# A change to a kernel

A Trainium2 kernel in Tile for eight cores. Each change is traced through the code before it is run; then its result is given, and at the end why.

## The inputs

From the reference program:

~~~python
D_MODEL = 1024
BATCH = 1
SEQ = 2048
DEPTH = 1
CTX_LEN = 256
GRID_W = 64
MIX_W = 2 * D_MODEL
SSD_W = MIX_W // 2
HY_W = MIX_W - SSD_W
SSD_HEADDIM = 64
SSD_HEADS = SSD_W // SSD_HEADDIM
SSD_GROUPS = 2
SSD_STATE = 128
SSD_CONV = 3
CHUNK = 128
HY_CONV = 3
HY_EMB = 33
HY_BANDS = (HY_EMB - 1) // 2
HY_FILT_W = 64
HY_TARGET = 1e-2
HY_FAST_PCT = 0.3
HY_SLOW_PCT = 1.5
HY_MIN_DECAY = math.log(HY_TARGET) / HY_SLOW_PCT
HY_MAX_DECAY = math.log(HY_TARGET) / HY_FAST_PCT
EPS = 1e-6
XBC_W = SSD_W + 2 * SSD_GROUPS * SSD_STATE
COL_ZS = 0
COL_XBC = COL_ZS + SSD_W
COL_DT = COL_XBC + XBC_W
COL_ZH = COL_DT + 2 * SSD_HEADS
COL_HY = COL_ZH + HY_W
IN_W = COL_HY + 3 * HY_W
kernel_name = 'hymba_ssd_hyena_prefix_dit'
~~~

The reference program's inputs, by name, type and shape, before any split over the cores:

~~~text
x: bfloat16 [1, 2048, 1024]
c: bfloat16 [1, 1024]
ctx: bfloat16 [1, 256, 1024]
c_ctx: bfloat16 [1024]
norm_w: bfloat16 [1, 1024]
ada_w: bfloat16 [1, 1024, 3072]
ada_b: bfloat16 [1, 3072]
w_in: bfloat16 [1, 1024, 6688]
ssd_conv_w: bfloat16 [1, 3, 1536]
ssd_conv_b: bfloat16 [1, 1536]
dt_bias: bfloat16 [1, 2, 16]
a_log: bfloat16 [1, 2, 16]
d_skip: bfloat16 [1, 2, 16]
hy_conv_w: bfloat16 [1, 3, 3072]
hy_conv_b: bfloat16 [1, 3072]
filt_w1: bfloat16 [1, 33, 64]
filt_b1: bfloat16 [1, 64]
filt_w2: bfloat16 [1, 64, 64]
filt_b2: bfloat16 [1, 64]
filt_w3: bfloat16 [1, 64, 64]
filt_b3: bfloat16 [1, 64]
filt_w4: bfloat16 [1, 64, 2048]
filt_freq: bfloat16 [1, 64]
hy_bias: bfloat16 [1, 1024]
gnorm_w: bfloat16 [1, 2048]
w_out: bfloat16 [1, 2048, 1024]
final_norm_w: bfloat16 [1024]
~~~

## The kernel

This version passes the check below. Parts that the changes do not touch are left out, as marked.

~~~python
import math
import numpy as np
import concourse.bass as bass
from concourse import mybir
import concourse.tile as tile
from concourse.libnrt import CoreAddress, logical_to_physical_core_id, get_dma_mask_from_physical
BF = mybir.dt.bfloat16
F32 = mybir.dt.float32
AF = mybir.ActivationFunctionType
OP = mybir.AluOpType
ALL = [list(range(8))]
EPS = 1e-6
W8 = ("core_a", "core_b", "hbm")
C_ZS, C_XBC, C_DT, C_ZH, C_HY = 0, 1024, 2560, 2592, 3616
def input_shard_spec():
    return {
        "x": (None, W8, None),
        "ctx": (None, W8, None),
        "ada_w": (None, None, W8),
        "ada_b": (None, W8),
        "dt_bias": (None, None, W8),
        "a_log": (None, None, W8),
        "d_skip": (None, None, W8),
        "hy_bias": (None, W8),
    }
def fft_consts():
# ... lines 27 to 32 left out
    for b in range(32):
        q[:, b, 0] = np.cos(2 * np.pi * n1 * b / 64)
        q[:, b, 1] = -np.sin(2 * np.pi * n1 * b / 64) if b else np.cos(np.pi * n1)
    for m in range(4):
        F1[m, :, :, :, m] = q
# ... lines 38 to 49 left out
    R = np.zeros((128, 64))
    I = np.zeros((128, 64))
# ... lines 52 to 67 left out
    for b in range(32):
        G1[0, b] = (2 if b else 1) * np.cos(2 * np.pi * n1 * b / 64) / 4096
        G1[1, b] = (-2 * np.sin(2 * np.pi * n1 * b / 64) if b else np.cos(np.pi * n1)) / 4096
    G = np.zeros((2, 64, 2, 32))
    for m in range(2):
        G[m, :, m, :] = G1.reshape(64, 32)
    G = G.reshape(2, 64, 2, 8, 2, 2).transpose(0, 1, 4, 2, 3, 5)
    return (F1.reshape(128, 256), Mu.reshape(128, -1), Mi.reshape(128, -1),
            sp.reshape(128, -1), G.reshape(128, 64))
def perm_positions():
    j, m, n1 = np.meshgrid(np.arange(16), np.arange(4), np.arange(32), indexing="ij")
    return (64 * n1 + 4 * j + m).reshape(-1)
def kernel(tc, ins, outs):
    nc = tc.nc
    out = outs[0]
    V, A, P, T = nc.vector, nc.scalar, nc.gpsimd, nc.tensor
# ... lines 84 to 87 left out
    F1, Mu, Mi, sp, G = fft_consts()
    L = 2048
# ... lines 90 to 106 left out
    d_F1 = nc.inline_tensor(F1.astype(bfn), name="cF1")
# ... lines 108 to 118 left out
    with ExitStack() as es:
        cp = es.enter_context(tc.sbuf_pool(name="cp", bufs=1))
        xp = es.enter_context(tc.sbuf_pool(name="xp", bufs=1))
        wk = es.enter_context(tc.sbuf_pool(name="wk", bufs=2))
        pp = es.enter_context(tc.psum_pool(name="pp", bufs=1))
        share = dict(win="A", x0="A", sdf="BC", zz="hpv", stt="BC", of0="hpv", of1="BC", nm="cF1", yg1_0="xdt", yg1_1="G", x1="D", ys="D", y2_1="F",
                     yh="E", o1_1="E", cl="E", cvb="H", xn="F", u="F", yg0_0="F", yg0_1="junk", h3g="G", xcg="G", XTu="G", y2_0="G", xs="I",
                     w_bc="xdt", bc_in="hpv", w_dta="xsc", dl="BCc", cnn="junk", xdc="junk", cn="BC", ada_w="hpv", gb="src0", fnw="src1", craw="feat", gath0="H", gath1="cM")
        def sb(shape, dt, name):
            return cp.tile(shape, dt, name=name, tag=share.get(name, name))
        def wt(shape, dt, tag, bufs=2):
            return wk.tile(shape, dt, name=tag, tag=tag, bufs=bufs)
        def ps(tag, shape=(128, 512), dt=F32, bufs=None):
            if tag == "yT":
                return pp.tile(list(shape), dt, name="yT", tag="yT", bufs=2)
            return pp.tile(list(shape), dt, name=tag, tag="ps", bufs=6)
        SY, AC, PO = nc.sync, nc.scalar, nc.gpsimd
        class gated:
            def __init__(self, on):
                self.on = on
            def __enter__(self):
                state["gate"] = self.on
            def __exit__(self, *a):
                state["gate"] = None
        state = {"gate": None}
        sync_dma = SY.dma_start
        def ld(**kw):
            i = sync_dma(**kw)
            if state["gate"] is not None:
                a, b = (getattr(q, "ins", q) for q in (i, state["gate"]))
                tc.add_manual_dep(a, b.name, mybir.DependencyInfo(mybir.DependencyClass.Sync, mybir.DependencyReason.SCHED_ONLY), reason="gate")
            return i
# ... lines 151 to 160 left out
        mk = sb([128, 5, 128], BF, "mk")
        ident = mk[:, 4, :]
        ngt = sb([128, 17], F32, "ngt")
        dl = sb([128, 128], F32, "dl")
# ... lines 165 to 188 left out
        cF1 = sb([128, 256], BF, "cF1")
# ... lines 190 to 199 left out
        def ldw(name, col, eng):
            w = cp.tile([128, 8, 128], BF, name=name, tag="w", bufs=4)
            ld(out=w[:], in_=w_in[:, :, bass.ds(pid * 128 + col, 128)])
            return w
        w_dt = sb([128, 8, 2, 2], BF, "w_dt")
        w_dta = sb([128, 8, 32], BF, "w_dta")
        def f32(src, shape, name):
            o = sb(shape, F32, name)
            V.tensor_copy(o[:], src[:])
            return o
        neghalf = sb([128, 2], F32, "neghalf")
        V.memset(neghalf[:], -0.5)
        def rsqrt_mean(dst, ssum, n, np_=128):
            w = ssum.shape[-1]
            V.tensor_scalar(dst, ssum, 1.0 / n, EPS, OP.mult, OP.add)
            P.tensor_tensor(dst, dst, neghalf[0:np_, 0:w], OP.pow)
# ... lines 216 to 227 left out
        xg0 = xp.tile([128, 8, 8, 160], BF, name="xg0", offset=0)
        xg1 = xp.tile([128, 8, 8, 128], BF, name="xg1", offset=20480)
        sc1 = sb([64, 1], F32, "sc1")
        sc2 = sb([64, 3], F32, "sc2")
        MAGIC = 1.5 * 2.0 ** 23
        h3 = sb([64, 256], BF, "h3")
        h3g = sb([64, 8, 256], BF, "h3g")
        win = sb([128, 16, 128], BF, "win")
        ENG = mybir.EngineType
        with tc.manual_schedule(engines={ENG.DVE, ENG.Activation}):
# ... lines 238 to 243 left out
            ad_i = V.tensor_tensor(ad[:], adps[:, 0:6].rearrange("p (i j) -> p i j", i=3), adab[:].unsqueeze(2).broadcast_to([128, 3, 2]), OP.add)
            with tc.collective(replica_groups=ALL, shared_outs=[adg[:]], sems=1) as cc:
                inc = cc.remote_dma_broadcast_einops(adg[:], ad[:].rearrange("p i j -> p (i j)"), remote_sem=cc.sems[0], repeat="R p f -> S p R f")
                cc.wait_inc(cc.sems[0], inc, acquire=[adg[:]])
            adv = adg[:].rearrange("p r (i j) -> p (r i) j", i=3)
            with gated(ad_i):
                ld(out=w_bc[:], in_=w_in[:, :, C_XBC + 1024:C_XBC + 1536])
                for i in range(4):
# ... lines 252 to 263 left out
            def window(a, b):
                for j in range(a, b):
                    A.activation(win[:, j, :], dl[:], AF.Exp, scale=ngt[:, j:j + 1])
            window(0, 4)
            rsqrt_mean(rx[:], ss[:], 1024)
# ... lines 269 to 271 left out
            V.tensor_scalar(cn[:], cl[:], rc[:], None, OP.mult)
            tpc = ps("tp", (128, 8, 32), BF)
            tps = []
            tps.extend([ps("tp", (128, 4, 128), BF) for _ in range(2)] for _ in range(2))
            def turn(t2):
                for kk in range(8):
                    T.transpose(tps[t2][kk // 4][:, kk % 4, :], xn[:, t2, 128 * kk:128 * kk + 128], ident)
            turn(0)
            for kk in range(8):
                T.transpose(tpc[:, kk, :], cn[:, 128 * kk:128 * kk + 128], mk[0:32, 4, 0:32])
            V.scalar_tensor_tensor(asc[:], adv[:, 8:16, :], 1.0, nw[:].unsqueeze(2).broadcast_to([128, 8, 2]), OP.add, OP.mult)
            def modulate(dst, src, kk, eng):
                if eng is V:
                    return V.tensor_scalar(dst, src, asc[:, kk, 0:1], adv[:, kk, 0:1], OP.mult, OP.add)
                return A.activation(dst, src, AF.Identity, scale=asc[:, kk, 0:1], bias=adv[:, kk, 0:1])
            ctm = wt([128, 8, 32], F32, "t1")
            for q in range(4):
                modulate(src0[:, q, 32:160], tps[0][0][:, q, :], q, V)
                modulate(src0[:, 4 + q, 32:160], tps[0][1][:, q, :], 4 + q, A)
            V.tensor_tensor(ctm[:], tpc[:], asc[:, :, 1:2].broadcast_to([128, 8, 32]), OP.mult)
            last_src0 = V.tensor_tensor(src0[:, :, 0:32], ctm[:], adv[:, 0:8, 1:2].broadcast_to([128, 8, 32]), OP.add)
            with gated(last_src0):
                w_xs = ldw("w_xs", C_XBC, SY)
                ld(out=fw4[:], in_=w4r[:, :, bass.ds(pid * 128, 128)])
            window(4, 10)
            V.tensor_scalar(xn[:, 1, :], xl[:, 1, :], rx[:, 1:2], None, OP.mult)
            turn(1)
            fw1f = f32(fw1, [33, 64], "fw1f")
            fbf = f32(fb, [64, 4], "fbf")
            V.tensor_scalar(sc1[:], fbf[:, 3:4], 1.0 / (2 * math.pi), None, OP.mult)
            V.tensor_scalar(sc2[:], fbf[:, 0:3], sc1[:], None, OP.mult)
            fw23f = f32(fw23, [64, 2, 64], "fw23f")
            state["cur"] = feat
            for q in range(4):
                last_src = modulate(src1[:, q, :], tps[1][0][:, q, :], q, V)
                modulate(src1[:, 4 + q, :], tps[1][1][:, q, :], 4 + q, A)
            window(10, 12)
            def layer(l):
                zp = ps("mm", (64, 256))
                T.matmul(zp[:], fw1f[:] if l == 0 else fw23f[:, l - 1, :], (state["cur"])[:], start=True, stop=True)
                yv = wt([64, 256], F32, "t1")
                rv = wt([64, 256], F32, "t2")
                V.tensor_scalar(yv[:], zp[:], sc1[:], sc2[:, l:l + 1], OP.mult, OP.add)
                V.tensor_scalar(rv[:], yv[:], MAGIC, MAGIC, OP.add, OP.subtract)
                V.tensor_tensor(yv[:], yv[:], rv[:], OP.subtract)
                hn = h3 if l == 2 else wt([64, 256], F32, "E")
                A.activation(hn[:], yv[:], AF.Sin, scale=6.283185)
                state["cur"] = hn
        with tc.collective(replica_groups=ALL, shared_outs=[xg0[:], xg1[:]], sems=2) as cc:
            inc = cc.remote_dma_broadcast_einops(xg0[:].rearrange("p r k t -> p r (k t)"), src0[:].rearrange("p k t -> p (k t)"), remote_sem=cc.sems[0], repeat="R p f -> S p R f")
            inc1 = cc.remote_dma_broadcast_einops(xg1[:].rearrange("p r k t -> p r (k t)"), src1[:].rearrange("p k t -> p (k t)"), remote_sem=cc.sems[1], repeat="R p f -> S p R f")
            cc.wait_inc(cc.sems[0], inc, acquire=[xg0[:]])
            cc.wait_inc(cc.sems[1], inc1, acquire=[xg1[:]])
        with gated(last_src):
            ld(out=skp[:], in_=ins["hy_bias"][0:1, :])
            ld(out=dtb[:], in_=ins["dt_bias"][:].broadcast_to([128, 2, 2]))
            ld(out=alg[:], in_=ins["a_log"][:].broadcast_to([128, 2, 2]))
            ld(out=cF1[:], in_=d_F1[:, :])
            ld(out=csp[:].rearrange("p a b -> p (a b)"), in_=d_sp[:, :])
            for d in range(2):
                ld(out=w_dt[:, :, d, :], in_=w_in[:, :, bass.ds(pid * 2 + C_DT + 16 * d, 2)])
            for h in range(2):
                ld(out=dsk[64 * h:64 * h + 64, :], in_=ins["d_skip"][:, :, h].broadcast_to([64, 2]))
            ld(out=gw[:], in_=ins["gnorm_w"][0].rearrange("(i c) -> c i", i=2)[bass.ds(pid * 128, 128), :])
        h3v = h3g[:].rearrange("p r (a b) -> p (r a) b", a=2)
        bc_in32 = sb([128, 8, 300], F32, "bc_in")
        bc_in = bc_in32[:].bitcast(BF)
        bc32 = sb([128, 8, 300], F32, "bc")
        bc = bc32[:].bitcast(BF)
        xcg = sb([128, 8, 256], BF, "xcg")
        ones = sb([128, 128], BF, "ones")
        V.memset(ones[:], 1.0)
        fw4sd = sb([64, 2, 128], BF, "fw4sd")
        dgc = sb([128, 4, 3, 128], BF, "dgc")
        with tc.issue_after(last_src.ins):
            bcwf = f32(bcw, [128, 4, 4], "bcwf")
        hcwf = sb([128, 3, 3], F32, "hcwf")
        hcbf = sb([128, 3], F32, "hcbf")
        scwf = sb([128, 3], F32, "scwf")
        scbf = sb([128, 1], F32, "scbf")
        def flat(ap):
            return ap.rearrange("p a b -> p (a b)")
        hold = {}
        def g_bc():
            cvs = []
            cvb = sb([128, 4, 4, 64], F32, "cvb")
            def fin(i):
                A.activation(bc_in[:, 4 * (i % 2), 256 * (i // 2):256 * (i // 2) + 256], flat(cvs[i]), AF.Silu)
            for i in range(4):
                g, isc = i % 2, i // 2
                o = ps("mm", (128, 288))
                for kk in range(8):
                    T.matmul(o[:, 0:160], w_bc[:, kk, 128 * i:128 * i + 128], src0[:, kk, :], start=kk == 0, stop=kk == 7)
                for kk in range(8):
                    T.matmul(o[:, 160:288], w_bc[:, kk, 128 * i:128 * i + 128], src1[:, kk, :], start=kk == 0, stop=kk == 7)
                cv = cvb[:, i]
                cvs.append(cv)
                pv = o[:, 32:288].rearrange("p (r t) -> p r t", t=64)
                A.activation(cv, pv, AF.Identity, bias=bcwf[:, i, 3:4], scale=bcwf[:, i, 1:2])
                V.scalar_tensor_tensor(cv[:, :, 1:64], pv[:, :, 0:63], bcwf[:, i, 0:1], cv[:, :, 1:64], OP.mult, OP.add)
                hold["cv"] = V.scalar_tensor_tensor(cv[:, :, 0:63], pv[:, :, 1:64], bcwf[:, i, 2:3], cv[:, :, 0:63], OP.mult, OP.add)
                V.tensor_copy(bc_in[:, 4 * g, 512 + 32 * isc:544 + 32 * isc], o[:, 0:32])
                with tc.issue_after(last_src.ins):
                    V.tensor_copy(bc_in[:, 4 * g, 576 + 4 * isc:580 + 4 * isc], bcw[:, i, :])
                if i < 2:
                    window(12 + 2 * i, 14 + 2 * i)
                if i in (1, 2):
                    layer(i - 1)
                yield
            with tc.issue_after(hold["cv"].ins):
                V.tensor_copy(hcwf[:], hcw[:])
                V.tensor_copy(hcbf[:], hcb[:])
                V.tensor_copy(scwf[:], scw[:])
                V.tensor_copy(scbf[:], scb[:])
                for q in range(4):
                    for t3 in range(3):
                        V.tensor_scalar(dgc[:, q, t3, :], ident, scwf[:, t3:t3 + 1] if q == 0 else hcwf[:, q - 1, t3:t3 + 1], None, OP.mult)
            od = ps("mm", (128, 2, 32))
            for t2 in range(2):
                for kk in range(8):
                    l = src1[:, kk, :] if t2 else src0[:, kk, 32:160]
                    T.matmul(od[:, t2, :], l, w_dta[:, kk, :], start=kk == 0, stop=kk == 7)
                V.tensor_copy(bc_in32[:, :, 292 + 4 * t2:296 + 4 * t2].rearrange("p s (d h) -> p s d h", d=2),
                              od[:, t2, :].rearrange("p (d s h) -> p s d h", d=2, h=2))
            for i in range(4):
                fin(i)
            layer(2)
            with tc.collective(replica_groups=ALL, shared_outs=[h3g[:]], sems=1, stream="f") as cc:
                inc2 = cc.remote_dma_broadcast_einops(h3g[:], h3[:], remote_sem=cc.sems[0], repeat="R p f -> S p R f")
                cc.wait_inc(cc.sems[0], inc2, acquire=[h3g[:]])
            seen = sb([1, 2], BF, "seen")
            xc_i = P.tensor_copy(seen[:], xg0[0:1, 0, 0, 0:2])
            for g in range(2):
                with tc.issue_after((xc_i if g else last_src).ins):
                    hold["last_bc"] = V.tensor_copy(bc_in[:, 4 * g + 1:4 * g + 4, 0:584], bc_in[:, 4 * g, 0:584].unsqueeze(1).broadcast_to([128, 3, 584]))
            with tc.collective(replica_groups=ALL, shared_outs=[bc32[:]], sems=1, stream="b") as cc:
                inc = cc.remote_dma_broadcast_einops(bc32[:], bc_in32[:], remote_sem=cc.sems[0], rearrange="R p S f -> S p R f")
                cc.wait_inc(cc.sems[0], inc, acquire=[bc32[:]])
            yield
        def Bc(ch):
            return bc[:, ch // 2, 128 * (ch % 2):128 * (ch % 2) + 128]
        def Cc(ch):
            return bc[:, ch // 2, 256 + 128 * (ch % 2):384 + 128 * (ch % 2)]
        HH = sb([128, 2, 32, 128], BF, "H")
        Hr, Hi = HH[:, 0], HH[:, 1]
        def g_fwd(XT, res):
            As = wt([128, 32, 2, 64], BF, "big8", bufs=2)
            Asv = As[:].rearrange("p b r (j m) -> p j (b r) m", j=16)
            for j2 in range(8):
                o = ps("mm", (128, 2, 256))
                for jj in range(2):
                    T.matmul(o[:, jj, :], XT[:, 2 * j2 + jj, :], cF1[:], start=True, stop=True)
                src = o[:].rearrange("p j (q m) -> p j q m", m=4)
                if j2 % 2:
                    A.activation(Asv[:, 2 * j2:2 * j2 + 2], src, AF.Copy)
                else:
                    V.tensor_copy(Asv[:, 2 * j2:2 * j2 + 2], src)
                if j2 % 2:
                    yield
            A2 = wt([128, 32, 128], BF, "big8", bufs=2)
            for b8 in range(4):
                o = ps("tp", (128, 8, 128), BF)
                for b in range(8):
                    T.transpose(o[:, b, :], As[:, 8 * b8 + b].rearrange("p r n -> p (r n)"), ident)
                V.tensor_copy(A2[:, 8 * b8:8 * b8 + 8, :], o[:])
                yield
            res.append(A2)
        def g_filt():
            sdf = sb([128, 2, 16, 128], BF, "sdf")
            sf, df = sdf[:, 0], sdf[:, 1]
            for j2 in range(8):
                hp = ps("mm", (128, 2, 2, 128))
                for jj in range(2):
                    T.matmul(flat(hp[:, jj]), h3v[:, 2 * j2 + jj, :], flat(fw4sd[:]), start=True, stop=True)
                V.tensor_tensor(sdf[:, :, 2 * j2:2 * j2 + 2, :].rearrange("p u j c -> p j u c"), hp[:],
                                win[:, 2 * j2:2 * j2 + 2, :].unsqueeze(2).broadcast_to([128, 2, 2, 128]), OP.mult)
                if j2 == 0:
                    h0 = ps("mm", (1, 128))
                    T.matmul(h0[:], h3v[:, 0, 0:1], fw4[:, 0, :], start=True, stop=True)
                    V.tensor_tensor(sf[0:1, 0, :], h0[:], skp[:], OP.add)
                    V.tensor_copy(df[0:1, 0, :], h0[:])
                if j2 % 2:
                    yield
            for XT, H, which in ((sf, Hr, 0), (df, Hi, 1)):
                res = []
                yield from g_fwd(XT, res)
                A2 = res[0]
                for b4 in range(8):
                    o = ps("mm", (128, 4, 128))
                    for bb in range(4):
                        b = 4 * b4 + bb
                        if b == 0:
                            T.matmul(o[:, bb, :], csp[:, which, :], A2[:, b, :], start=True, stop=True)
                            continue
                        T.matmul(o[0:64, bb, :], cMu[:, b, 64 * which:64 * which + 64], A2[:, b, :], start=True, stop=True)
                    if b4 == 0:
                        A.activation(H[:, 0, :], o[:, 0, :], AF.Copy, scale=1.0 - 2 * which)
                    lo = 0 if b4 else 1
                    if which == 0 or b4 % 2 == 0:
                        V.tensor_scalar(H[0:64, 4 * b4 + lo:4 * b4 + 4, :], o[0:64, lo:4], 1.0 - 2 * which, None, OP.mult)
                    else:
                        A.activation(H[0:64, 4 * b4:4 * b4 + 4, :], o[0:64], AF.Copy, scale=1.0 - 2 * which)
                    if b4 % 4 == 3:
                        lo = 1 if b4 == 3 else 16
                        SY.dma_start(out=H[64:128, lo:4 * b4 + 4, :], in_=H[0:64, lo:4 * b4 + 4, :])
                    if b4 % 2:
                        yield
        def proj(w, c, rh):
            o = ps("mm", (128, 512))
            for kk in range(8):
                if c == 0:
                    rhs = xg0[:, 4 * rh:4 * rh + 4, kk, 32:160]
                else:
                    rhs = xg1[:, 4 * rh:4 * rh + 4, kk, :]
                T.matmul(o[:], w[:, kk, :], rhs, start=kk == 0, stop=kk == 7)
            return o
        def tview(tl, c, rh):
            return tl[:, 1024 * c + 512 * rh:1024 * c + 512 * rh + 512]
        def g_conv(w, q, fin):
            pend = None
            def conv(c, rh, yb):
                o2 = ps("mm", (128, 8, 64))
                T.matmul(o2[:], dgc[:, q, 1, :], yb[:], start=True, stop=False, skip_group_check=True)
                T.matmul(o2[:, :, 1:64], dgc[:, q, 0, :], yb[:, :, 0:63], start=False, stop=False, skip_group_check=True)
                T.matmul(o2[:, :, 0:63], dgc[:, q, 2, :], yb[:, :, 1:64], start=False, stop=True, skip_group_check=True)
                fin(c, rh, flat(o2[:]))
            for c in range(2):
                for rh in range(2):
                    o = proj(w, c, rh)
                    yb = wt([128, 8, 64], BF, "yb", bufs=3)
                    A.activation(flat(yb[:]), o[:], AF.Copy)
                    if pend:
                        conv(*pend)
                    pend = (c, rh, yb)
                    yield
            conv(*pend)
            yield
        def g_gate(w, dst):
            for c in range(2):
                for rh in range(2):
                    o = proj(w, c, rh)
                    A.activation(tview(dst, c, rh), o[:], AF.Silu)
                    yield
        def tok(tl, ch):
            off = 1024 * (ch % 2) + 128 * (ch // 2)
            return tl[:, off:off + 128]
        xs = sb([128, 2048], BF, "xs")
        xsc = sb([128, 256], BF, "xsc")
        BCc = sb([128, 2, 256], BF, "BCc")
        craw = sb([128, 2, 256], BF, "craw")
        cpar = sb([128, 2, 4], F32, "cpar")
        dt = sb([128, 18, 4], F32, "dt")
        dn = sb([128, 18, 4], F32, "dn")
        aneg = sb([128, 4], F32, "aneg")
        abf = sb([128, 18, 4], BF, "abf")
        te = sb([128, 18, 4], F32, "te")
        ee = sb([128, 18, 4], F32, "ee")
        dec = sb([128, 18, 4], F32, "dec")
        eev = ee[:].rearrange("p c (d h) -> p c d h", d=2)
        gwf = sb([128, 2], F32, "gwf")
        dsum = sb([128, 1], F32, "dsum")
        def g_dt():
            P.tensor_copy(xcg[:].rearrange("p k (r t) -> p k r t", r=8), xg0[:, :, :, 0:32].rearrange("p r k t -> p k r t"))
            with tc.issue_after(hold["last_bc"].ins):
                V.tensor_copy(gwf[:], gw[:])
                V.tensor_tensor(fw4sd[:, 0, :], fw4[:, 0, :], fw4[:, 1, :], OP.add)
                V.tensor_tensor(fw4sd[:, 1, :], fw4[:, 0, :], fw4[:, 1, :], OP.subtract)
                V.tensor_tensor(dsum[:], dsk[:, 0:1], dsk[:, 1:2], OP.add)
            yield from g_conv(w_xs, 0, lambda c, rh, o: A.activation(tview(xs, c, rh), o, AF.Silu, bias=scbf[:]))
            dtp = ps("mm", (128, 2, 4))
            for m in range(2):
                for kk in range(8):
                    T.matmul(dtp[:, m, :], xcg[:, kk, 128 * m:128 * m + 128], w_dt[:, kk].rearrange("p d h -> p (d h)"), start=kk == 0, stop=kk == 7)
            bias = dtb[:].rearrange("p d h -> p (d h)")
            V.tensor_tensor(dt[:, 16:18], dtp[:], bias.unsqueeze(1).broadcast_to([128, 2, 4]), OP.add)
            V.tensor_tensor(dt[:, 0:16].rearrange("p (r t) e -> p r t e", t=2), bc32[:, :, 292:300].rearrange("p r (t e) -> p r t e", t=2),
                            bias.unsqueeze(1).unsqueeze(1).broadcast_to([128, 8, 2, 4]), OP.add)
            V.tensor_scalar(dn[:], dt[:], -1.0, None, OP.mult)
            V.tensor_tensor(dn[:], dt[:], dn[:], OP.min)
            o = ps("mm", (128, 256))
            for kk in range(8):
                T.matmul(o[:], w_xs[:, kk, :], xcg[:, kk, :], start=kk == 0, stop=kk == 7)
            V.tensor_copy(craw[:].rearrange("p i (r t) -> p i r t", r=8), bc[:, :, 512:576].rearrange("p r (i t) -> p i r t", i=2))
            V.tensor_copy(cpar[:].rearrange("p i t -> p (i t)"), bc[:, 0, 576:584])
            cvs = []
            for src, w0, w1, w2, b in ((o[:], scwf[:, 0:1], scwf[:, 1:2], scwf[:, 2:3], scbf[:]),
                                       *((craw[:, i, :], cpar[:, i, 0:1], cpar[:, i, 1:2], cpar[:, i, 2:3], cpar[:, i, 3:4]) for i in range(2))):
                cv = wt([128, 256], F32, "cvx", bufs=3)
                A.activation(cv[:], src, AF.Identity, bias=b, scale=w1)
                V.scalar_tensor_tensor(cv[:, 1:256], src[:, 0:255], w0, cv[:, 1:256], OP.mult, OP.add)
                V.scalar_tensor_tensor(cv[:, 0:255], src[:, 1:256], w2, cv[:, 0:255], OP.mult, OP.add)
                cvs.append(cv)
            yield
            for cv, dst in zip(cvs, (xsc[:], BCc[:, 0, :], BCc[:, 1, :])):
                A.activation(dst, cv[:], AF.Silu)
            A.activation(dn[:], dn[:], AF.Exp)
            A.activation(aneg[:], alg[:].rearrange("p d h -> p (d h)"), AF.Exp)
            A.activation(dn[:], dn[:], AF.Ln, bias=1.0)
            V.scalar_tensor_tensor(dt[:], dt[:], 0.0, dn[:], OP.max, OP.add)
            V.scalar_tensor_tensor(abf[:], dt[:], -1.0, aneg[:].unsqueeze(1).broadcast_to([128, 18, 4]), OP.mult, OP.mult)
            yield
            cum = ps("mm", (128, 5, 72))
            ab2 = abf[:].rearrange("p c e -> p (c e)")
            for i, m in enumerate([mk[:, 2, :], mk[:, 3, :], mk[:, 0, :], mk[:, 1, :], ones[:]]):
                T.matmul(cum[:, i, :], m, ab2, start=True, stop=True)
            cmv = cum[:].rearrange("p i (c d h) -> p i c d h", d=2, h=2)
            tev = te[:].rearrange("p c (d h) -> p c d h", d=2)
            for d in range(2):
                A.activation(tev[:, :, d, :], cmv[:, d, :, d, :], AF.Exp)
                A.activation(eev[:, :, d, :], cmv[:, 2 + d, :, d, :], AF.Exp)
            A.activation(dec[:].rearrange("p c e -> p (c e)"), cum[:, 4, :], AF.Exp)
            yield
        def g_states():
            xdt = hold["xdt"] = sb([128, 16, 2, 128], BF, "xdt")
            stt = hold["stt"] = sb([128, 18, 256], BF, "stt")
            xdc = sb([128, 2, 2, 128], BF, "xdc")
            pend = None
            def fin(c0, n, bt, xe):
                for q2 in range(0, n, 2):
                    so = ps("ss", (128, 2, 256))
                    for q in range(2):
                        T.matmul(so[:, q, :], bt[:, q2 + q, :], xe[:, q2 + q, :], start=True, stop=True)
                    A.activation(stt[:, c0 + q2:c0 + q2 + 2, :], so[:], AF.Copy)
            for grp in ([16, 17], [0, 1, 2, 3], [12, 13, 14, 15], [4, 5, 6, 7], [8, 9, 10, 11]):
                n, c0 = len(grp), grp[0]
                xt = ps("tp", (128, 4, 2, 128), BF)
                for q, ch in enumerate(grp):
                    if ch < 16:
                        xc, bcc = tok(xs, ch), Bc(ch)
                    else:
                        xc, bcc = xsc[:, 128 * (ch - 16):128 * (ch - 15)], BCc[:, 0, 128 * (ch - 16):128 * (ch - 15)]
                    T.transpose(xt[:, q, 0, :], xc, ident)
                    T.transpose(xt[:, q, 1, :], bcc, ident)
                bt = wt([128, 4, 128], BF, "bt", bufs=2)
                V.tensor_copy(bt[:, 0:n], xt[:, 0:n, 1, :])
                xd = xdc[:] if c0 == 16 else xdt[:, c0:c0 + n]
                for d in range(2):
                    V.tensor_tensor(xd[:, :, d, :].rearrange("p c (h q) -> p c h q", h=2),
# ... lines 610 to 615 left out
                if pend:
                    fin(*pend)
                pend = (c0, n, bt, xe)
            yield
            fin(*pend)
            hold["hpv"] = stt
            orders = [[16, 17] + list(range(16)), [17, 16] + list(range(15, -1, -1))]
            prevs = [stt[:, orders[d][0], 128 * d:128 * d + 128] for d in range(2)]
# ... lines 624 to 636 left out
        def g_gb():
            gb.append(sb([128, 1024], BF, "gb"))
            for hf in range(2):
                o = ps("mm")
                dg = wt([128, 4, 128], BF, "t1")
                with tc.issue_after(hold["last_bc"].ins):
                    V.tensor_tensor(dg[:], ident.unsqueeze(1).broadcast_to([128, 4, 128]), adv[:, 16 + 4 * hf:20 + 4 * hf, 0:1].broadcast_to([128, 4, 128]), OP.mult)
                T.matmul(o[:], ones[:], flat(dg[:]), start=True, stop=True)
                A.activation(gb[0][:, 512 * hf:512 * hf + 512], o[:], AF.Copy)
                yield
# ... lines 647 to 649 left out
        def fin_v(c, rh, o):
            o2 = o.rearrange("p (r a q) -> p a r q", r=4, a=2)
            for a in range(2):
                V.scalar_tensor_tensor(uw[:, c, a, 4 * rh:4 * rh + 4], o2[:, a], hcbf[:, 2:3],
                                       tview(x1, c, rh).rearrange("p (r a q) -> p a r q", r=4, a=2)[:, a], OP.add, OP.mult)
        def g_x1v():
            yield from g_conv(w_x1, 2, lambda c, rh, o: A.activation(tview(x1, c, rh), o, AF.Identity, bias=hcbf[:, 1:2]))
            yield from g_conv(w_v, 3, fin_v)
        def g_spec():
            XTu = sb([128, 16, 128], BF, "XTu")
            uv = u[:].rearrange("p (j q) -> p j q", j=16)
            for j8 in range(2):
                o = ps("tp", (128, 8, 128), BF)
                for j in range(8):
                    T.transpose(o[:, j, :], uv[:, 8 * j8 + j], ident)
                V.tensor_copy(XTu[:, 8 * j8:8 * j8 + 8, :], o[:])
                yield
# ... lines 667 to 669 left out
            Y = hold["Y"] = wt([128, 32, 128], BF, "big8", bufs=2)
            for b4 in range(8):
# ... lines 672 to 683 left out
                V.tensor_tensor(t2[:], t2[:], Hi[:, 4 * b4:4 * b4 + 4, :], OP.mult)
                (P if b4 % 2 else V).tensor_tensor(Y[:, 4 * b4:4 * b4 + 4, :], t1[:], t2[:], OP.add)
                yield
        yg32 = [None, None]
        yo32 = [None, None]
        rrs = [[None, None], [None, None]]
        def exchange(i, c):
            yg, yo = yg32[i][c], yo32[i][c]
            with tc.collective(replica_groups=ALL, shared_outs=[yo[:]], sems=1, stream=f"y{i}{c}") as cc:
                inc = cc.remote_dma_broadcast_einops(yo[:], yg[:], remote_sem=cc.sems[0], rearrange="R p S f -> S p R f")
                cc.wait_inc(cc.sems[0], inc, acquire=[yo[:]])
            sst = wt([128, 1], F32, "sst")
            V.tensor_reduce(sst[:], yo[:, :, 64], axis=mybir.AxisListType.X, op=OP.add)
            rrs[i][c] = wt([128, 1], F32, f"rr{i}")
            rsqrt_mean(rrs[i][c][:], sst[:], 1024)
        def g_ssd(zs):
            xdt, hpv = hold["xdt"], hold["hpv"]
            ys = sb([128, 2048], BF, "ys")
            yg32[0] = [sb([128, 8, 65], F32, f"yg0_{c}") for c in range(2)]
            yo32[0] = [cp.tile([128, 8, 65], F32, name=f"yo0_{c}", tag="w", bufs=4) for c in range(2)]
# ... lines 704 to 708 left out
            def close(c4):
                sl = slice(512 * c4, 512 * c4 + 512)
                V.scalar_tensor_tensor(ys[:, sl], xs[:, sl], dsum[:], yTs[c4][:], OP.mult, OP.add)
                V.tensor_tensor(ys[:, sl], ys[:, sl], zs[:, sl], OP.mult)
                c, r4 = c4 // 2, 4 * (c4 % 2)
                A.activation(yg32[0][c][:].bitcast(BF)[:, r4:r4 + 4, 0:128], ys[:, sl].rearrange("p (r t) -> p r t", r=4), AF.Copy, scale=gwf[:, 0:1])
                A.activation(y2[:, sl], ys[:, sl], AF.Square)
            def sums(c4):
                c, r4 = c4 // 2, 4 * (c4 % 2)
                so = ps("mm", (128, 4))
                for q in range(4):
                    T.matmul(so[:, q:q + 1], y2[:, 512 * c4 + 128 * q:512 * c4 + 128 * q + 128], ones[:, 0:1], start=True, stop=True)
                V.tensor_copy(yg32[0][c][:, r4:r4 + 4, 64], so[:])
            def fin(c4, cq, ch, M, ti):
                if cq == 0:
                    yTs[c4] = ps("yT", (128, 512))
                yc = yTs[c4][:, 128 * cq:128 * cq + 128]
                for h in range(2):
                    for d in range(2):
                        T.matmul(yc[64 * h:64 * h + 64, :], xdt[:, ch, d, 64 * h:64 * h + 64], M[:, d, h, :], start=d == 0, stop=False, skip_group_check=True)
                for d in range(2):
                    T.matmul(yc, ti[:, d].rearrange("p h q -> p (h q)"), ident, start=False, stop=d == 1, skip_group_check=True)
                if cq == 3:
                    close(c4)
            for c4 in range(4):
                for cq in range(4):
# ... lines 735 to 742 left out
                    for d in range(2):
                        T.matmul(flat(sg[:, d]), mk[:, 2 + d, :], flat(am[:, cq % 2, d]), start=True, stop=False, skip_group_check=True)
                        T.matmul(flat(sg[:, d]), ident, nm[:, d, :].unsqueeze(1).broadcast_to([128, 2, 128]), start=False, stop=True, skip_group_check=True)
                    gi = ps("tp", (128, 512))
                    T.matmul(gi[:, 0:128], Bc(ch), Cc(ch), start=True, stop=True)
                    T.matmul(gi[:, 128:384], Cc(ch), hpv[:, ch, :], start=True, stop=True)
                    E = wt([128, 2, 2, 128], BF, "E")
# ... lines 750 to 755 left out
                    M = wt([128, 2, 2, 128], BF, "M", bufs=3)
                    V.tensor_tensor(M[:].rearrange("p d h j -> p (d h) j"), E[:].rearrange("p d h j -> p (d h) j"), gm[:].unsqueeze(1).broadcast_to([128, 4, 128]), OP.mult)
                    if len(pend) == 2:
                        fin(*pend.pop(0))
                    pend.append((c4, cq, ch, M, ti))
                    if cq == 3 and c4:
# ... lines 762 to 764 left out
                    yield
            fin(*pend.pop(0))
            yield
            fin(*pend.pop(0))
            yield
            yield
# ... lines 771 to 773 left out
        def g_x0(zh):
            x0 = hold["x0"] = sb([128, 2048], BF, "x0")
            yield from g_conv(w_x0, 1, lambda c, rh, o: V.scalar_tensor_tensor(tview(x0, c, rh), o, hcbf[:, 0:1], tview(zh, c, rh), OP.add, OP.mult))
        def g_inv():
            Y, x0 = hold["Y"], hold["x0"]
            Bs = wt([128, 64, 2, 32], BF, "big8", bufs=2)
            for b4 in range(8):
# ... lines 781 to 785 left out
                for rr_ in range(2):
                    if b4 % 2:
                        A.activation(dst[:, rr_], src[:, rr_], AF.Copy)
                    else:
                        V.tensor_copy(dst[:, rr_], src[:, rr_])
                yield
            Bt = wt([128, 32, 128], BF, "big8", bufs=2)
            for b8 in range(4):
                o = ps("tp", (128, 8, 128), BF)
                for b in range(8):
                    m = 8 * b8 + b
                    T.transpose(o[:, b, :], Bs[:, 2 * m:2 * m + 2].rearrange("p n r b -> p (n r b)"), ident)
                if b8 % 2:
                    A.activation(Bt[:, 8 * b8:8 * b8 + 8, :], o[:], AF.Copy)
                else:
                    V.tensor_copy(Bt[:, 8 * b8:8 * b8 + 8, :], o[:])
                yield
# ... lines 803 to 805 left out
            yo32[1] = [cp.tile([128, 8, 65], F32, name=f"yo1_{c}", tag="w", bufs=4) for c in range(2)]
            def last(c, m16):
                o = ps("mm", (128, 32, 16))
                for m in range(16):
                    T.matmul(flat(o[:, 2 * m:2 * m + 2, :]), Bt[:, 16 * m16 + m, :], cG[:, 32 * c:32 * c + 32], start=True, stop=True)
                dv = yh[:, 1024 * c:1024 * c + 1024].rearrange("p (q n) -> p q n", n=64)[:, :, 32 * m16:32 * m16 + 32]
                xv = x0[:, 1024 * c:1024 * c + 1024].rearrange("p (q n) -> p q n", n=64)[:, :, 32 * m16:32 * m16 + 32]
                V.tensor_tensor(dv, o[:].rearrange("p n q -> p q n"), xv, OP.mult)
            def gate(c):
                sl = slice(1024 * c, 1024 * c + 1024)
                A.activation(y2[:, sl], yh[:, sl], AF.Square)
                V.tensor_scalar(yg32[1][c][:].bitcast(BF)[:, :, 0:128], yh[:, sl].rearrange("p (r t) -> p r t", r=8), gwf[:, 1:2], None, OP.mult)
            def send(c):
                so = ps("mm", (128, 8))
                for b in range(8):
                    T.matmul(so[:, b:b + 1], y2[:, 1024 * c + 128 * b:1024 * c + 128 * b + 128], ones[:, 0:1], start=True, stop=True)
                V.tensor_copy(yg32[1][c][:, :, 64], so[:])
                exchange(1, c)
# ... lines 824 to 830 left out
            send(0)
            yield
            last(1, 1)
            gate(1)
            yield
            yield
            send(1)
            yield
        def g_oproj(i, tt, wo, o1):
            for hf in range(2):
                o = ps("mm")
                yv = yo32[i][tt][:].bitcast(BF)
                for R in range(8):
                    T.matmul(o[:], yv[:, R, 0:128], wo[:, 8 * i + R, 512 * hf:512 * hf + 512], start=R == 0, stop=R == 7)
                sl = slice(512 * hf, 512 * hf + 512)
                tg = wt([128, 512], F32, "am")
                V.scalar_tensor_tensor(tg[:], o[:], rrs[i][tt][:], gb[0][:, sl], OP.mult, OP.mult)
                (P if (i, tt) == (0, 1) else V).tensor_tensor(o1[:, sl], tg[:], xl[:, tt, sl] if i == 0 else o1[:, sl], OP.add)
                yield
        def drive(*gens):
            live = list(gens)
            while live:
                for it in list(live):
                    g, n = it
                    for _ in range(n):
                        try:
                            next(g)
                        except StopIteration:
                            live.remove(it)
                            break
        def take(g, n):
            for _ in range(n):
                if next(g, "end") == "end":
                    return
        with tc.manual_schedule(engines={ENG.PE, ENG.Activation}):
            drive((g_bc(), 1))
            with gated(hold["last_bc"]):
                w_x1 = ldw("w_x1", C_HY + 1024, SY)
                w_v = ldw("w_v", C_HY + 2048, SY)
                ld(out=cM[:, 0:6144], in_=d_Mu[:, :])
                w_x0 = ldw("w_x0", C_HY, SY)
                cG = sb([128, 64], BF, "cG")
                ld(out=cG[:], in_=d_G[:, :])
                ld(out=cM[:, 6144:10240], in_=d_Mi[:, :])
            filt, gdt, gx = g_filt(), g_dt(), g_x1v()
            take(gdt, 4)
            drive((g_gb(), 1))
            take(filt, 2)
            take(gdt, 1)
            take(filt, 2)
            for n in range(3):
                take(filt, 4)
                take(gx, 1)
                take(gdt, 1)
            take(gdt, 1)
            gst = g_states()
            while True:
                if next(gst, "end") == "end":
                    break
                take(filt, 4)
                take(gx, 1)
            drive((filt, 4), (gx, 1))
            w_zh = ldw("w_zh", C_ZH, SY)
            w_zs = ldw("w_zs", C_ZS, SY)
            spec = g_spec()
            zz = sb([128, 2, 2048], BF, "zz")
            zs, zh = zz[:, 0], zz[:, 1]
            drive((g_gate(w_zh, zh), 1))
            drive((g_gate(w_zs, zs), 1))
            gz = g_x0(zh)
            n = 0
            while True:
                if next(spec, "end") == "end":
                    break
                n += 1
                if n % 4 == 0:
                    take(gz, 1)
            drive((gz, 1))
            wo = xp.tile([128, 16, 1024], BF, name="wo", offset=0)
            def g_x0inv():
                wor = ins["w_out"][0].rearrange("(k p) c -> p k c", p=128)
                for i in range(4):
                    SY.dma_start(out=wo[:, 4 * i:4 * i + 4, :], in_=wor[:, 4 * i:4 * i + 4, :])
                yield from g_inv()
            tail = g_x0inv()
            ssd = g_ssd(zs)
            fnw = sb([128, 1024], BF, "fnw")
            SY.dma_start(out=fnw[:], in_=ins["final_norm_w"][:].unsqueeze(0).broadcast_to([128, 1024]))
            o1t = [xp.tile([128, 1024], F32, name="o1_0", offset=32768)]
            gos = [g_oproj(0, 0, wo, o1t[0]), None]
            for n in range(1, 20):
                next(ssd)
                if 3 < n <= 18:
                    take(tail, 1)
            take(gos[0], 1)
            take(tail, 1)
            take(ssd, 1)
            take(tail, 1)
            drive((gos[0], 1))
            drive((ssd, 1))
# ... lines 931 to 939 left out
        for tt in range(2):
            with tc.manual_schedule(engines={ENG.PE, ENG.Activation}):
                if tt:
                    drive((gos[1], 1))
# ... lines 944 to 947 left out
                for _ in g_oproj(1, tt, wo, o1):
                    sl = slice(512 * hf, 512 * hf + 512)
                    A.activation(fj[:, sl], o1[:, sl], AF.Square, accum_out=fs[:, hf:hf + 1])
                    (V if hf else P).tensor_tensor(o1[:, sl], o1[:, sl], fnw[:, sl], OP.mult)
                    hf += 1
                fr = wt([128, 1], F32, "frr")
# ... lines 954 to 956 left out
                V.tensor_scalar(of[:, 0:512], o1[:, 0:512], fr[:], None, OP.mult)
                A.activation(of[:, 512:1024], o1[:, 512:1024], AF.Copy, scale=fr[:])
                ofs.append(of)
            with tc.collective(replica_groups=ALL, shared_outs=[gath[tt]], sems=2, stream=f"o{tt}") as cc:
                for arm in tc.SwitchCoreId([mybir.EngineType.Pool], n=128):
# ... lines 962 to 964 left out
                    R = arm.logical % 8
                    if R:
                        for hf in range(2):
                            sl = slice(512 * hf, 512 * hf + 512)
                            cc.remote_dma(gath[tt][:, hf * 4 + R // 2, 512 * (R % 2):512 * (R % 2) + 512], ofs[tt][:, sl], remote_sem=cc.sems[hf],
                                          pid=peer.pnc, routing_id=peer.rid, dma_engine_mask=get_dma_mask_from_physical(arm.pa.phys, to))
                    else:
                        cc.wait_entry_barrier(synchronizes=[gath[tt]])
                        tot = 0
                        for q in range(1, 8):
                            fr_ = logical_to_physical_core_id(l0 + q, arm.node_id_4)
                            tot += bin(get_dma_mask_from_physical(fr_, to)).count("1")
                        for hf in range(2):
                            cc.wait_inc(cc.sems[hf], tot, acquire=[gath[tt][:, 4 * hf:4 * hf + 4]])
            with tc.If(pid == 0):
                SY.dma_start(out=orv[tt, :, 0], in_=ofs[tt][:])
                for hf in range(2):
# ... lines 982 to 984 left out
~~~

## The check

Each version is built for the chip and then run in the instruction-level simulator with its race detector on. The run must end, and the outputs must be finite and agree with the reference within bounds. A version can fail by a data race, a semaphore race, a deadlock, NaN or inf, wrong values, a read of memory that it has not written, or a refusal by the build. The simulator fills memory that was never written with NaN and refuses most reads of bytes that still belong to an earlier tile. Tile gives a tile its slot at its first write; tiles of one tag take their slots in the order in which the code first writes them, while other ready work may be reordered; a deadlock over slots is found when the kernel is built.

## Change 1, to the kernel above

~~~diff
--- before.py
+++ after.py
@@ -314,8 +314,10 @@
                 V.tensor_scalar(yv[:], zp[:], sc1[:], sc2[:, l:l + 1], OP.mult, OP.add)
                 V.tensor_scalar(rv[:], yv[:], MAGIC, MAGIC, OP.add, OP.subtract)
                 V.tensor_tensor(yv[:], yv[:], rv[:], OP.subtract)
+                state["arg"] = yv
+            def sine(l):
                 hn = h3 if l == 2 else wt([64, 256], F32, "E")
-                A.activation(hn[:], yv[:], AF.Sin, scale=6.283185)
+                A.activation(hn[:], state["arg"][:], AF.Sin, scale=6.283185)
                 state["cur"] = hn
         with tc.collective(replica_groups=ALL, shared_outs=[xg0[:], xg1[:]], sems=2) as cc:
             inc = cc.remote_dma_broadcast_einops(xg0[:].rearrange("p r k t -> p r (k t)"), src0[:].rearrange("p k t -> p (k t)"), remote_sem=cc.sems[0], repeat="R p f -> S p R f")
@@ -375,17 +377,24 @@
                     V.tensor_copy(bc_in[:, 4 * g, 576 + 4 * isc:580 + 4 * isc], bcw[:, i, :])
                 if i < 2:
                     window(12 + 2 * i, 14 + 2 * i)
-                if i in (1, 2):
-                    layer(i - 1)
+                if i == 1:
+                    fin(0)
+                    layer(0)
+                elif i == 2:
+                    sine(0)
+                elif i == 3:
+                    layer(1)
+                    fin(1)
+                    fin(2)
+                    sine(1)
                 yield
             with tc.issue_after(hold["cv"].ins):
                 V.tensor_copy(hcwf[:], hcw[:])
                 V.tensor_copy(hcbf[:], hcb[:])
                 V.tensor_copy(scwf[:], scw[:])
                 V.tensor_copy(scbf[:], scb[:])
-                for q in range(4):
-                    for t3 in range(3):
-                        V.tensor_scalar(dgc[:, q, t3, :], ident, scwf[:, t3:t3 + 1] if q == 0 else hcwf[:, q - 1, t3:t3 + 1], None, OP.mult)
+                for t3 in range(3):
+                    V.tensor_scalar(dgc[:, 0, t3, :], ident, scwf[:, t3:t3 + 1], None, OP.mult)
             od = ps("mm", (128, 2, 32))
             for t2 in range(2):
                 for kk in range(8):
@@ -393,17 +402,16 @@
                     T.matmul(od[:, t2, :], l, w_dta[:, kk, :], start=kk == 0, stop=kk == 7)
                 V.tensor_copy(bc_in32[:, :, 292 + 4 * t2:296 + 4 * t2].rearrange("p s (d h) -> p s d h", d=2),
                               od[:, t2, :].rearrange("p (d s h) -> p s d h", d=2, h=2))
-            for i in range(4):
-                fin(i)
-            layer(2)
-            with tc.collective(replica_groups=ALL, shared_outs=[h3g[:]], sems=1, stream="f") as cc:
-                inc2 = cc.remote_dma_broadcast_einops(h3g[:], h3[:], remote_sem=cc.sems[0], repeat="R p f -> S p R f")
-                cc.wait_inc(cc.sems[0], inc2, acquire=[h3g[:]])
+            fin(3)
             seen = sb([1, 2], BF, "seen")
             xc_i = P.tensor_copy(seen[:], xg0[0:1, 0, 0, 0:2])
             for g in range(2):
                 with tc.issue_after((xc_i if g else last_src).ins):
                     hold["last_bc"] = V.tensor_copy(bc_in[:, 4 * g + 1:4 * g + 4, 0:584], bc_in[:, 4 * g, 0:584].unsqueeze(1).broadcast_to([128, 3, 584]))
+            with tc.issue_after(hold["last_bc"].ins):
+                for q in range(3):
+                    for t3 in range(3):
+                        V.tensor_scalar(dgc[:, 1 + q, t3, :], ident, hcwf[:, q, t3:t3 + 1], None, OP.mult)
             with tc.collective(replica_groups=ALL, shared_outs=[bc32[:]], sems=1, stream="b") as cc:
                 inc = cc.remote_dma_broadcast_einops(bc32[:], bc_in32[:], remote_sem=cc.sems[0], rearrange="R p S f -> S p R f")
                 cc.wait_inc(cc.sems[0], inc, acquire=[bc32[:]])
@@ -873,7 +881,13 @@
                 ld(out=cG[:], in_=d_G[:, :])
                 ld(out=cM[:, 6144:10240], in_=d_Mi[:, :])
             filt, gdt, gx = g_filt(), g_dt(), g_x1v()
-            take(gdt, 4)
+            take(gdt, 1)
+            layer(2)
+            sine(2)
+            with tc.collective(replica_groups=ALL, shared_outs=[h3g[:]], sems=1, stream="f") as cc:
+                inc2 = cc.remote_dma_broadcast_einops(h3g[:], h3[:], remote_sem=cc.sems[0], repeat="R p f -> S p R f")
+                cc.wait_inc(cc.sems[0], inc2, acquire=[h3g[:]])
+            take(gdt, 3)
             drive((g_gb(), 1))
             take(filt, 2)
             take(gdt, 1)
~~~

### Trace

1. The diff, hunk by hunk.
 - Hunk 1 splits `layer(l)`. The part up to the subtract stays and stores `state["arg"] = yv` (wk tag "t1", 2 slots). The Sin moves to a new `sine(l)`, which writes `hn` (tag "E", or `h3`).
 - Hunk 2 changes the loop of `g_bc`: i=1 runs `fin(0)`, `layer(0)`; i=2 runs `sine(0)`; i=3 runs `layer(1)`, `fin(1)`, `fin(2)`, `sine(1)`. The early `dgc` work shrinks to q=0.
 - Hunk 3 leaves only `fin(3)` after the loop, drops `layer(2)` and the `h3g` collective there, and puts `dgc` rows 1..3 after `last_bc`.
 - Hunk 4 runs `take(gdt, 1)`, then `layer(2)`, `sine(2)`, the `h3g` collective (stream "f"), then `take(gdt, 3)`. Buffers whose order may move: `h3g` and `xcg` (cp pool, one slot for their tag), `zp` in the "ps" tag (6 slots), and Pool work.

2. Does `sine` read the intended `yv`? The argument is set by layer(0) at i=1 and read by sine(0) at i=2. Layer(1) sets it at i=3 and sine(1) reads it in the same trip. Layer(2) and sine(2) are adjacent. No other assignment of `state["arg"]` lies between. Tag "t1" has two slots, and the "t1" tiles `ctm`, yv0, yv1, yv2, then `dg` follow in that order; yv0 is released by the ACT Sin before slot reuse matters. `state["cur"]` starts as `feat`; layer(1) needs sine(0), traced one trip earlier, and layer(2) needs sine(1). Sin takes an fp32 SBUF tile as before, so the operands are legal. The values are the same.

3. Does each `fin(i)` find its data? At i=1 `cvs` holds cvs[0] and cvs[1], and `fin(0)` uses cvs[0], whose two `scalar_tensor_tensor` updates were traced at i=0. At i=3, `fin(1)` and `fin(2)` use finished entries. After the loop `fin(3)` uses the last. Destinations are 4*(i%2), 256*(i//2): (0, 0..255), (4, 0..255), (0, 256..511), (4, 256..511). All four precede the replication copy `hold["last_bc"]`, which reads columns 0..583 of rows 0 and 4. The dependency tracker orders ACT writes before those DVE reads. Closed by that copy remaining after `fin(3)`.

4. Is `dgc` complete before use? `dgc[:, 0]` is read by the first conv (q=0), and it is written under `issue_after(hold["cv"].ins)`. Rows 1..3 are `dgc[:, 1 + q]` with `hcwf[:, q]` for q=0..2, equal to the former `hcwf[:, q - 1]` for q=1..3. They are written in `g_bc`, ahead of `g_x1v` (q=2, 3) and `g_x0` (q=1). The added edge goes from `last_bc` to later DVE work, and `last_bc` depends on `xc_i` and thus on `xg0`, not on `dgc`. No cycle here.

5. Which buffers does the moved collective touch? `shared_outs=[h3g[:]]` with `h3g = sb([64, 8, 256], BF, "h3g")`. The `share` table gives `h3g="G"`, and also `xcg="G"`, `XTu="G"`, `y2_0="G"`, `yg1_1="G"`. The pool is `cp` with `bufs=1`, so one slot serves all of them in turn. Question: is the order of first writes of tag "G" unchanged?

6. Before the change, the collective in `g_bc` wrote `h3g` and was traced before `g_dt` began. The first statement of `g_dt` is `P.tensor_copy(xcg[:]...)`. The order was `h3g`, then `xcg`. That copy could be held until the `h3g` readers (the `h3v` matmuls of `g_filt`) were done, because the first `xcg` reader comes later on PE.

7. After the change, `take(gdt, 1)` runs `g_dt` to its first yield. That executes the `xcg` copy, then the first trip of `g_conv` (proj c=0, rh=0). Only afterwards come `layer(2)`, `sine(2)` and the collective that writes `h3g`. The `sb()` calls still create `h3g` before `xcg`, but a slot goes out at first write, in the code's order of writes. So `xcg` takes slot "G" first, and `h3g` must wait for `xcg` to be released.

8. When is `xcg` released? Its readers are the `dtp` matmuls (`xcg[:, kk, 128 * m:128 * m + 128]`) and `T.matmul(o[:], w_xs[:, kk, :], xcg[:, kk, :], ...)`, both after `yield from g_conv(...)`. `g_conv` yields four times in its loops (2 x 2) and once after `conv(*pend)`: five yields. The driver takes 1 + 3 = 4, then `take(filt, 2)`, then `take(gdt, 1)` which reaches yield 5, then `take(filt, 2)`, then in the n=0 trip `take(filt, 4)`, `take(gx, 1)`, `take(gdt, 1)`. Only this last one traces the `xcg` matmuls.

9. Where does PE read `h3g`? In `g_filt`, each j2 does `T.matmul(flat(hp[:, jj]), h3v[:, 2 * j2 + jj, :], ...)`. The first `take(filt, 2)` covers j2=0..3, the second j2=4..7. All 16 of these matmuls, and the `h0` one, are traced before the `xcg` matmuls of step 8.

10. Can PE swap them? The block is `tc.manual_schedule(engines={ENG.PE, ENG.Activation})`, so PE keeps the code's order. The cycle is then:
 - the `h3g` write waits for slot "G", held by `xcg`;
 - `xcg` is released only after the `dtp` and `w_xs` x `xcg` matmuls;
 - those stand on PE behind the `h3v` matmuls;
 - the `h3v` matmuls wait for the `h3g` write.
 Nothing printed breaks it: "G" has one slot, and no line of the diff alters `share`. Reordering on Pool does not help, since the first-write order within a tag is fixed.

11. Remaining places. The "ps" ring follows PE order: o(0), o(1), zp0, o(2), o(3), zp1, od, first proj, zp2. Each is drained by ACT or DVE without needing a later tile; `yb` is copied before the next conv. ACT meets the `yb` copy, which waits for `xg0`, before Sin of layer 2; `xg0` does not depend on `h3`. The bc32 collective now precedes the h3g one on every core alike, so no core-to-core mismatch appears. Tag "H" keeps its order: `cvb` is finished at `fin(3)`, ahead of the `HH` writes in `g_filt`.

12. Weighing: the arithmetic and indices hold. The one fault is the reversed first writes of `h3g` and `xcg` in the single slot "G", against a fixed PE order. It does not depend on timing, and it should be met while the kernel is being built, before any value is computed. Left-out parts such as g_states and g_ssd come later and do not bear on it. The forecast is a slot deadlock.

Verdict before the run: it deadlocks (chance of passing: 4 in 100).

### Result

The version deadlocked.

~~~text
concourse.bass_interp.DeadlockException: Deadlock detected!
Tile wo_1719 (needed by I-1814, InstDMACopy from kernel.py::927) is waiting for a slot of tag 'offset=0 bytes=32768 bufs=1 align_bytes=32' of pool 'xp' (bufs=1); live tiles on the bytes of that tag's free slots: xg0_175, xg1_176.
Tile nm_1729 (needed by I-1730, InstTensorScalarPtr from kernel.py::716) is waiting for a slot of tag 'cF1' of pool 'cp' (bufs=1); all of that tag's slots are held by cF1_152.
Tile h3g_180 (needed by I-557, InstRemoteDMABroadcastHostgenTriggerAnt from kernel.py::887) is waiting for a slot of tag 'G' of pool 'cp' (bufs=1); all of that tag's slots are held by xcg_333.
Tile w_zh_1345 (needed by I-1346, InstDMACopy from kernel.py::146) is waiting for a slot of tag 'w' of pool 'cp' (bufs=4); all of that tag's slots are held by w_v_524, w_x0_527, w_x1_522, w_xs_278.
If the tiles on a line above must be live at the same time, raise bufs= for their tag or give some of them another tag.
If tiles on the same bytes must be live at the same time, give one of them other bytes, for example with offset= or a larger ring window.
Core 0, ins I-559, InstRemoteDMABroadcastHostgenTriggerAnt from kernel.py::888 deadlocked waiting for instruction I-557, InstRemoteDMABroadcastHostgenTriggerAnt from kernel.py::887 to complete in instruction I-559
Core 0, ins I-560, InstRemoteWaitInc from kernel.py::889 deadlocked waiting for instruction I-559, InstRemoteDMABroadcastHostgenTriggerAnt from kernel.py::888 to complete in instruction I-560
Core 0, ins I-560, InstRemoteWaitInc from kernel.py::889 deadlocked waiting for instruction I-557, InstRemoteDMABroadcastHostgenTriggerAnt from kernel.py::887 to start in instruction I-560
Core 0, ins I-622, InstMatmult from kernel.py::453 deadlocked waiting for instruction I-560, InstRemoteWaitInc from kernel.py::889 to complete in instruction I-622
[cut]
~~~

## Trying a fix

Steps 7 to 10 found this: `h3g_180`, needed by I-557, waits for tag 'G', held by `xcg_333`, and I-622 waits behind it. With both tiles in the one slot of 'G' and the PE order as it is, a repair must first-write `h3g` before `xcg`; moving the copy behind the collective keeps the change's early projection.

~~~diff
--- before.py
+++ after.py
@@ -540,5 +540,4 @@
         dsum = sb([128, 1], F32, "dsum")
         def g_dt():
-            P.tensor_copy(xcg[:].rearrange("p k (r t) -> p k r t", r=8), xg0[:, :, :, 0:32].rearrange("p r k t -> p k r t"))
             with tc.issue_after(hold["last_bc"].ins):
                 V.tensor_copy(gwf[:], gw[:])
@@ -888,4 +887,5 @@
                 inc2 = cc.remote_dma_broadcast_einops(h3g[:], h3[:], remote_sem=cc.sems[0], repeat="R p f -> S p R f")
                 cc.wait_inc(cc.sems[0], inc2, acquire=[h3g[:]])
+            P.tensor_copy(xcg[:].rearrange("p k (r t) -> p k r t", r=8), xg0[:, :, :, 0:32].rearrange("p r k t -> p k r t"))
             take(gdt, 3)
             drive((g_gb(), 1))
~~~

Slot 'G' goes to `h3g` first; the `h3v` matmuls release it, then `xcg` is written, ahead of its matmuls in the PE order. No tile grows and no tag changes. The remaining waits for `wo`, `nm` and `w_zh` should be consequences of the stalled PE. The risk is a second ordering fault, in the reversed "b" and "f" collectives or in a shared tag of a left-out part; neither shows in the printed order. Chance of passing: 88 in 100.

The patched version passed the check.

The run confirms that writing `h3g` first lets the build and the simulated check complete; the patched version was not run on a chip. The patch cures the fault for the check and keeps the later collective. It gives up the early `xcg` copy, which now waits for the `h3v` matmuls. A tag of its own for `xcg` in `share` is another place, at 4096 bytes per partition; whether they fit was not tried.

## Why change 1 failed

The stated rule on slots decides the case: a tile takes its slot at its first write, and the tiles of one tag are first written in code order. With `bufs=1` the second tile of "G" must wait for the last reader of the first. `manual_schedule` covers `ENG.PE`, so the PE order cannot give way.

Before the change `h3g` was written inside `g_bc`, which `drive` runs to its end before `g_dt` begins.

On a chip. The build stops while the instructions are being ordered, so no program exists and nothing reaches a chip.

The trace in hindsight. The forecast was right, and by the real cause. Steps 7 to 10, which decide it, hold. Two side remarks did not hold, and the verdict does not rest on them. In step 4, `issue_after` ties only instructions on the engine of the one it names, so `xc_i`, a Pool copy, puts no edge on the DVE copy `last_bc`. In step 3, `hold["last_bc"]` keeps only the g=1 copy, which reads row 4; the g=0 copy reads row 0. The passing run of the patched version, which changes only where the `xcg` copy stands, bears out step 11, which named no second fault, and step 12, which set the left-out lines aside.

To carry over. When a change moves the first write of a tile past other code, list every tile of its tag and compare the order of first writes. With one slot and a fixed PE order, check that the first holder's last reader stands on PE ahead of the next tile's readers.
